# Ordering on the Pool engine between the causal multiscale pooling and the interleaved low-part weight splits

A Trainium2 kernel in raw Bass, reviewed for correctness before it was run.

## The reference

~~~python
import jax, jax.numpy as jnp
from jax import lax
import numpy as np
D_MODEL = 1024
BATCH = 1
SEQ = 256
DEPTH = 2
CHUNK = 64
Q_BLOCK = 2 * CHUNK
N_META = 16
HEAD_DIM = 64
ATT_W = D_MODEL // 2
ATT_HEADS = ATT_W // HEAD_DIM
CONV_W = D_MODEL // 4
CONV_K = 31
POOL_W = D_MODEL // 4
POOL_WINDOWS = (2, 4, 8, 16)
POOL_GROUPS = len(POOL_WINDOWS)
POOL_GROUP_W = POOL_W // POOL_GROUPS
N_BRANCH = 3
IN_W = 3 * ATT_W + ATT_HEADS + 2 * CONV_W + POOL_W + N_BRANCH * D_MODEL
D_FF = ((8 * D_MODEL // 3 + 127) // 128) * 128
N_EXPERTS = 8
TOP_K = 2
D_FF_EXPERT = 7 * D_MODEL // 2
N_DENSE = (DEPTH + 1) // 2
N_MOE = DEPTH // 2
NEG_INF = -1e30
kernel_name = "hybrid_fox_conformer_pool_moe_trunk"
def rms_norm(x, g, eps=1e-6):
    xf = x.astype(jnp.float32)
    y = xf * lax.rsqrt(jnp.mean(xf * xf, axis=-1, keepdims=True) + eps)
    return (y * g.astype(jnp.float32)).astype(x.dtype)
def layer_norm(x, g, b, eps=1e-5):
    xf = x.astype(jnp.float32)
    mu = jnp.mean(xf, axis=-1, keepdims=True)
    var = jnp.mean(jnp.square(xf - mu), axis=-1, keepdims=True)
    y = (xf - mu) * lax.rsqrt(var + eps)
    return (y * g.astype(jnp.float32) + b.astype(jnp.float32)).astype(x.dtype)
def swiglu(h, wg, wu, wd):
    return (jax.nn.silu(h @ wg) * (h @ wu)) @ wd
def forgetting_attention(q, k, v, F):
    B, H, L, hd = q.shape
    nb = -(-L // Q_BLOCK)
    Lp = nb * Q_BLOCK
    pad = Lp - L
    pad4 = ((0, 0), (0, 0), (0, pad), (0, 0))
    q, k, v = jnp.pad(q, pad4), jnp.pad(k, pad4), jnp.pad(v, pad4)
    F = jnp.pad(F, ((0, 0), (0, 0), (0, pad)))
    qb = q.reshape(B, H, nb, Q_BLOCK, hd).transpose(2, 0, 1, 3, 4)
    Fb = F.reshape(B, H, nb, Q_BLOCK).transpose(2, 0, 1, 3)
    kpos = jnp.arange(Lp)
    scale = HEAD_DIM ** -0.5
    def block(args):
        qi, Fi, i = args
        s = jnp.einsum('bhqd,bhkd->bhqk', qi, k, preferred_element_type=jnp.float32) * scale
        s = s + Fi[..., None] - F[:, :, None, :]
        qpos = i * Q_BLOCK + jnp.arange(Q_BLOCK)
        s = jnp.where(kpos[None, :] <= qpos[:, None], s, NEG_INF)
        p = jax.nn.softmax(s, axis=-1)
        return jnp.einsum('bhqk,bhkd->bhqd', p.astype(v.dtype), v)
    out = lax.map(block, (qb, Fb, jnp.arange(nb)))
    return out.transpose(1, 2, 0, 3, 4).reshape(B, H, Lp, hd)[:, :, :L]
def causal_depthwise_conv(u, w, b):
    y = lax.conv_general_dilated(
        u, w[:, None, :].astype(u.dtype), window_strides=(1,), padding=[(CONV_K - 1, 0)],
        dimension_numbers=('NWC', 'WIO', 'NWC'), feature_group_count=u.shape[-1])
    return y + b
def causal_multiscale_pool(p):
    B, L, C = p.shape
    cs = lax.cumsum(p.astype(jnp.float32), axis=1)
    cs0 = jnp.pad(cs, ((0, 0), (1, 0), (0, 0)))
    t = jnp.arange(L)
    outs = []
    for g, w in enumerate(POOL_WINDOWS):
        c = cs0[:, :, g * POOL_GROUP_W:(g + 1) * POOL_GROUP_W]
        upper = c[:, 1:]
        lower = jnp.pad(c[:, :L + 1 - w], ((0, 0), (w - 1, 0), (0, 0)))
        cnt = jnp.minimum(t + 1, w).astype(jnp.float32)
        outs.append((upper - lower) / cnt[None, :, None])
    return jnp.concatenate(outs, axis=-1).astype(p.dtype)
def mixer_block(hn, w_in, b_in, q_norm, k_norm, w_attn_o, conv_w, conv_b, conv_ln_g, conv_ln_b,
                w_conv_o, pool_w, pool_scale, w_pool_o, w_out):
    B, L, _ = hn.shape
    z = hn @ w_in + b_in
    sizes = [ATT_W, ATT_W, ATT_W, ATT_HEADS, 2 * CONV_W, POOL_W, N_BRANCH * D_MODEL]
    q, k, v, fgl, conv_in, pool_in, gate = jnp.split(z, np.cumsum(sizes)[:-1].tolist(), axis=-1)
    q = rms_norm(q.reshape(B, L, ATT_HEADS, HEAD_DIM), q_norm).transpose(0, 2, 1, 3)
    k = rms_norm(k.reshape(B, L, ATT_HEADS, HEAD_DIM), k_norm).transpose(0, 2, 1, 3)
    v = v.reshape(B, L, ATT_HEADS, HEAD_DIM).transpose(0, 2, 1, 3)
    F = lax.cumsum(jax.nn.log_sigmoid(fgl.astype(jnp.float32)), axis=1).transpose(0, 2, 1)
    att = forgetting_attention(q, k, v, F).transpose(0, 2, 1, 3).reshape(B, L, ATT_W)
    y_att = att @ w_attn_o
    a, g = jnp.split(conv_in, 2, axis=-1)
    u = a * jax.nn.sigmoid(g)
    u = causal_depthwise_conv(u, conv_w, conv_b)
    u = jax.nn.silu(layer_norm(u, conv_ln_g, conv_ln_b))
    y_conv = u @ w_conv_o
    pm = causal_multiscale_pool(pool_in) - pool_in
    pm = jnp.einsum('blgc,gcd->blgd', pm.reshape(B, L, POOL_GROUPS, POOL_GROUP_W), pool_w)
    pm = pm.reshape(B, L, POOL_W) * pool_scale
    y_pool = pm @ w_pool_o
    gts = jax.nn.sigmoid(gate).reshape(B, L, N_BRANCH, D_MODEL)
    m = gts[:, :, 0] * y_att + gts[:, :, 1] * y_conv + gts[:, :, 2] * y_pool
    return m @ w_out
def moe_swiglu(h, w_router, b_router, w_e_gate, w_e_up, w_e_down):
    B, L, D = h.shape
    hf = h.reshape(B * L, D)
    logits = (hf @ w_router).astype(jnp.float32) + b_router.astype(jnp.float32)
    top_v, top_i = lax.top_k(logits, TOP_K)
    gates = jax.nn.softmax(top_v, axis=-1)
    combine = jnp.sum(jax.nn.one_hot(top_i, N_EXPERTS, dtype=jnp.float32) * gates[..., None], axis=1)
    out = jnp.zeros((B * L, D), jnp.float32)
    for e in range(N_EXPERTS):
        y = swiglu(hf, w_e_gate[e], w_e_up[e], w_e_down[e])
        out = out + combine[:, e:e + 1] * y.astype(jnp.float32)
    return out.astype(h.dtype).reshape(B, L, D)
def setup_inputs(seed: int = 0) -> dict:
    key = jax.random.key(seed)
    ks = iter(jax.random.split(key, 32))
    nrm = lambda shape, s: jax.random.normal(next(ks), shape, jnp.float32) * s
    gain = lambda shape: 1.0 + nrm(shape, 0.02)
    return {
        "x": nrm((BATCH, SEQ, D_MODEL), 1.0),
        "meta": nrm((N_META, D_MODEL), 1.0),
        "norm_mix": gain((DEPTH, D_MODEL)),
        "w_in": nrm((DEPTH, D_MODEL, IN_W), D_MODEL ** -0.5),
        "b_in": nrm((DEPTH, IN_W), 0.02),
        "q_norm": gain((DEPTH, HEAD_DIM)),
        "k_norm": gain((DEPTH, HEAD_DIM)),
        "w_attn_o": nrm((DEPTH, ATT_W, D_MODEL), ATT_W ** -0.5),
        "conv_w": nrm((DEPTH, CONV_K, CONV_W), CONV_K ** -0.5),
        "conv_b": nrm((DEPTH, CONV_W), 0.02),
        "conv_ln_g": gain((DEPTH, CONV_W)),
        "conv_ln_b": nrm((DEPTH, CONV_W), 0.02),
        "w_conv_o": nrm((DEPTH, CONV_W, D_MODEL), CONV_W ** -0.5),
        "pool_w": nrm((DEPTH, POOL_GROUPS, POOL_GROUP_W, POOL_GROUP_W), POOL_GROUP_W ** -0.5),
        "pool_scale": gain((DEPTH, POOL_W)),
        "w_pool_o": nrm((DEPTH, POOL_W, D_MODEL), POOL_W ** -0.5),
        "w_out": nrm((DEPTH, D_MODEL, D_MODEL), D_MODEL ** -0.5),
        "norm_ffn": gain((DEPTH, D_MODEL)),
        "w_ff_gate": nrm((N_DENSE, D_MODEL, D_FF), D_MODEL ** -0.5),
        "w_ff_up": nrm((N_DENSE, D_MODEL, D_FF), D_MODEL ** -0.5),
        "w_ff_down": nrm((N_DENSE, D_FF, D_MODEL), D_FF ** -0.5),
        "w_router": nrm((N_MOE, D_MODEL, N_EXPERTS), D_MODEL ** -0.5),
        "b_router": nrm((N_MOE, N_EXPERTS), 0.01),
        "w_e_gate": nrm((N_MOE, N_EXPERTS, D_MODEL, D_FF_EXPERT), D_MODEL ** -0.5),
        "w_e_up": nrm((N_MOE, N_EXPERTS, D_MODEL, D_FF_EXPERT), D_MODEL ** -0.5),
        "w_e_down": nrm((N_MOE, N_EXPERTS, D_FF_EXPERT, D_MODEL), D_FF_EXPERT ** -0.5),
    }
def reference(x, meta, norm_mix, w_in, b_in, q_norm, k_norm, w_attn_o, conv_w, conv_b, conv_ln_g,
              conv_ln_b, w_conv_o, pool_w, pool_scale, w_pool_o, w_out, norm_ffn, w_ff_gate, w_ff_up,
              w_ff_down, w_router, b_router, w_e_gate, w_e_up, w_e_down):
    B = x.shape[0]
    h = jnp.concatenate([jnp.broadcast_to(meta[None].astype(x.dtype), (B, N_META, D_MODEL)), x], axis=1)
    for l in range(DEPTH):
        hn = rms_norm(h, norm_mix[l])
        h = h + mixer_block(hn, w_in[l], b_in[l], q_norm[l], k_norm[l], w_attn_o[l], conv_w[l], conv_b[l],
                            conv_ln_g[l], conv_ln_b[l], w_conv_o[l], pool_w[l], pool_scale[l], w_pool_o[l],
                            w_out[l])
        hn = rms_norm(h, norm_ffn[l])
        if l % 2 == 0:
            i = l // 2
            h = h + swiglu(hn, w_ff_gate[i], w_ff_up[i], w_ff_down[i])
        else:
            i = l // 2
            h = h + moe_swiglu(hn, w_router[i], b_router[i], w_e_gate[i], w_e_up[i], w_e_down[i])
    return h[:, N_META:]
_drawn_inputs = setup_inputs
def setup_inputs(seed=0):
    import zlib
    import numpy as np
    out = dict(_drawn_inputs(seed))
    spreads = {}
    factors = {'q_norm': 4.259,
     'k_norm': 3.847,
     'pool_scale': 2.718,
     'conv_b': 3.209,
     'conv_ln_g': 3.131,
     'conv_ln_b': 4.129,
     'b_router': 2.857}
    for name, (base, spread) in spreads.items():
        noise = np.random.default_rng([zlib.crc32(name.encode()), seed]).standard_normal(out[name].shape)
        drawn = base * np.exp(spread * noise) if base else spread * noise
        out[name] = __import__('jax').numpy.asarray(drawn.astype(out[name].dtype))
    for name, factor in factors.items():
        out[name] = (out[name] * factor).astype(out[name].dtype)
    return out
~~~

## The kernel before

This version failed with a data race:

~~~text
RaceCondition: Serialization hazard (Pool instruction with Q7 core 0 reading SBUF partitions 64-79 then Pool instruction with Q7 core 4 reading SBUF partitions 64-79): the earlier instruction is Pool instruction #35 and engine Pool is only synchronized with Pool instructions through #33 when the current instruction issues; two Q7 cores both reading, or both writing, the same 16 SBUF partitions at the same time can corrupt data and hang the Pool engine (seen on trn2 hardware). Make the Pool engine wait for the earlier instruction's completion before it issues the current one.
Earlier instruction:
I-884 :  PL TensorTensor out=[dt.float32@poolo_70_set+34816:[[544, 64], [1, 16]]] in=[dt.float32@psb_64_set+36880:[[576, 64], [1, 16]], dt.float32@rcnt_set+2048:[[32, 64], [1, 16]]] op=AluOpType.mult  update:S[pool_step]++1
Current instruction:
I-886 :  PL TensorTensor wait:S[block_high_part]>=9 out=[dt.float32r@w_lo_set+4096:[[6144, 128], [1, 2048]]] in=[dt.float32@raw_49_set+4096:[[14336, 128], [1, 2048]], dt.float32@w_hi_set+4096:[[6144, 128], [1, 2048]]] op=AluOpType.subtract  update:S[block_low_part]++1
~~~

Parts that the change does not touch are left out, as marked.

~~~python
from contextlib import ExitStack
import numpy as np
import concourse.bass as bass
from concourse import mybir
ALU = mybir.AluOpType
ACT = mybir.ActivationFunctionType
F32 = mybir.dt.float32
F32R = mybir.dt.float32r
I32 = mybir.dt.int32
U32 = mybir.dt.uint32
AX_X = mybir.AxisListType.X
P = 128
BANK = 512
BANKS = 8
def trunk_program(nc, x, meta, norm_mix, w_in, b_in, q_norm, k_norm, w_attn_o, conv_w, conv_b, conv_ln_g,
                  conv_ln_b, w_conv_o, pool_w, pool_scale, w_pool_o, w_out, norm_ffn, w_ff_gate, w_ff_up,
                  w_ff_down, w_router, b_router, w_e_gate, w_e_up, w_e_down, out):
    _, SEQ, D = x.shape
    META = meta.shape[0]
    DEPTH, _, IN_W = w_in.shape
    HD = q_norm.shape[1]
    ATT_W = w_attn_o.shape[1]
    HEADS = ATT_W // HD
    TAPS, CONV_W = conv_w.shape[1:]
    GROUPS, GW = pool_w.shape[1:3]
    POOL_W = GROUPS * GW
    D_FF = w_ff_gate.shape[2]
    EXPERTS, D_FE = w_e_gate.shape[1], w_e_gate.shape[3]
    L = META + SEQ
    assert DEPTH == 2 and SEQ == 2 * P and META == 16 and 2 * HD == P and 2 * GW == P
    KD = D // P
    QT = ATT_W // P
    CT = CONV_W // P
    PT_ = POOL_W // P
    GT = 3 * KD
    FT = D_FF // P
    ET = D_FE // P
    COL_F = 3 * ATT_W
    COL_CONV = COL_F + HEADS
    COL_POOL = COL_CONV + 2 * CONV_W
    COL_GATE = COL_POOL + POOL_W
    PAD_C = TAPS - 1
    PAD_P = 16
    EPS_RMS, EPS_LN = 1e-6, 1e-5
    NEG = -1e30
    TOK = [(0, META), (META, P), (META + P, P)]
    S_COL = {2: (0, L), 1: (L, META + P), 0: (L + META + P, META)}
    SW = L + META + P + META
    SLOTS = SEQ
    HB = 2048
# ... lines 51 to 76 left out
    RING = 3
    index = {b[0]: n for n, b in enumerate(blocks)}
    NB = len(blocks)
    RAW, SPLIT = 7, 3
    FB = ET // 4
    ESEQ = []
# ... lines 83 to 86 left out
    EB = len(ESEQ)
    epos = {b: n for n, b in enumerate(ESEQ)}
    assert EB % RAW == 0 and EB % SPLIT == 0
    MAX_JOBS = EXPERTS + 2 * SEQ // (P + 1)
    TABLE = MAX_JOBS + 1
    order = []
    GATES_F, GATES_H = 2, GT - 2 * HEADS
    QK_AFTER = [(0, 1), (2,), (3,), (4,), (5,), (6,), (7,), ()]
# ... lines 95 to 123 left out
    NU = len(order)
    F_PG, F_T, F_O = 2, 3, 3 + FB
    EF = F_O + 4
    U_PG, U_H, U_T, U_O = 2, 3, 4, 3 + 2 * FB
    EU = U_O + 4
    ctx = ExitStack()
    with ctx:
        def sb(name, shape, dt=F32):
            return ctx.enter_context(nc.sbuf_tensor(name, shape, dt))
        def sem(name):
            return ctx.enter_context(nc.semaphore(name))
        psum = [ctx.enter_context(nc.psum_tensor(f"bank{i}", [P, BANK], F32)) for i in range(BANKS)]
# ... lines 136 to 146 left out
        NA = 2 * KD + 3 * QT + 2 * CT + PT_ + GT + 3 * CT + PT_ + 2
        NT = TAPS * CT
# ... lines 149 to 258 left out
        block_high = sem("block_high_part")
        block_low = sem("block_low_part")
        hn_raw = sem("normed_whole")
        hn_high = sem("normed_high_part")
# ... lines 263 to 320 left out
        N_PAR = [15, 15 + 2]
# ... lines 322 to 338 left out
        C_MIX, C_FFN = 0, KD
        C_Q = 2 * KD
        C_K = C_Q + QT
        C_V = C_K + QT
        C_CONV = C_V + QT
        C_POOL = C_CONV + 2 * CT
        C_GATE = C_POOL + PT_
        C_CB = C_GATE + GT
        C_LG = C_CB + CT
        C_LB = C_LG + CT
        C_PS = C_LB + CT
        C_QN = C_PS + PT_
        C_KN = C_QN + 1
# ... lines 352 to 368 left out
            last_unit["ff_up", i] = ("ffu", 2 * i + 1)
        KB = (FT + 3) // 4
        for half in range(2):
            last_unit["ff_down", half, KB - 1] = ("ffd", 4 * half + 3)
            for k in range(KB - 1):
                down_used_at["ff_down", half, k] = half * (KB - 1) + k + 1
        def splittable(n):
            if n < SPLIT:
                return unit["x", (KD // 2, KD - 1, KD - 1)[n]] + 0.5
            name = blocks[n - SPLIT][0]
            if name in down_used_at:
                return unit["ffd", 4 * name[1]] - 1 + (name[2] + 1) / (KB + 1)
            return unit[last_unit[name]]
        def wait_used(eng, n):
            name = blocks[n][0]
            if name in down_used_at:
                eng.wait_ge(down_used, down_used_at[name])
            else:
                eng.wait_ge(psum_ready, unit[last_unit[name]] + 1)
        def free_unit(eng, name):
            n = unit[name]
            if n >= BANKS:
                eng.wait_ge(taken, n - BANKS + 1)
            return psum[n % BANKS]
        def ready_unit(eng, name):
            eng.wait_ge(psum_ready, unit[name] + 1)
            return psum[unit[name] % BANKS]
        def wait_taken(eng, name):
            eng.wait_ge(taken, unit[name] + 1)
        def wait_etaken(eng, e, u):
            eng.wait_ge(e_taken, e * EU + (u + 2))
        def wait_split_used(eng, job, b):
            eng.wait_ge(split_used, job * EB + (b + 1 + SPLIT))
        A_X, A_Y = 0, 2 + 2 * FB
        A_SILU = [2] + [2 * i + 1 for i in range(1, FB)]
        A_TURN = [2 * i + 4 for i in range(FB - 1)] + [1 + 2 * FB]
        EA = A_Y + 2
        def wait_scalar(eng, job, n):
            eng.wait_ge(e_scalar, job * EA + (n + 1))
        def residual(n, kt):
            return (("x", kt), ("out", 0, kt), ("ffd", kt), ("out", 1, kt))[n]
        def score_tiles(l):
            return (2, 1, 0) if l == 0 else (2, 1)
        def scored(l, h, n):
            return sum(len(score_tiles(i)) * HEADS for i in range(l)) + len(score_tiles(l)) * h + n
        class Steps:
            def __init__(self, eng, semaphore):
                self.eng, self.semaphore, self.n = eng, semaphore, 0
            def did(self, instruction):
                self.n += 1
                instruction.then_inc(self.semaphore, 1)
                return self.n
            def settle(self, n=None):
                self.eng.wait_ge(self.semaphore, self.n if n is None else n)
        def load_params(eng, l):
            r = rows[:, 2 * l, :]
            for at, src in ((C_MIX, norm_mix[l]), (C_FFN, norm_ffn[l]), (C_Q, b_in[l, 0:COL_F]),
                            (C_CONV, b_in[l, COL_CONV:IN_W]), (C_CB, conv_b[l]), (C_LG, conv_ln_g[l]),
                            (C_LB, conv_ln_b[l]), (C_PS, pool_scale[l])):
                v = src.rearrange("(r p) -> r p", p=P)
                eng.dma_start(r[at:at + v.shape[0], :], v).then_inc(s_par[l], 16)
            for at, src in ((C_QN, q_norm), (C_KN, k_norm)):
                eng.dma_start(r[at:at + 1, :].rearrange("o (b n) -> o b n", b=2), src[l:l + 1, :].unsqueeze(1).broadcast_to([1, 2, HD])).then_inc(s_par[l], 16)
            eng.dma_start(rows[0:NT, 2 * l + 1, :], conv_w[l].rearrange("k (c p) -> (k c) p", p=P)).then_inc(s_par[l], 16)
            eng.dma_start(bf_bc[:, l, :], b_in[l:l + 1, COL_F:COL_CONV].broadcast_to([P, HEADS])).then_inc(s_par[l], 16)
            eng.dma_start(wf[:, l], w_in[l][:, COL_F:COL_CONV].rearrange("(k p) n -> p k n", p=P)).then_inc(s_par[l], 16)
            eng.wait_ge(pw_zeroed, 1)
            for odd in range(2):
                b = GW * odd
                eng.dma_start(pw[b:b + GW, l, :, b:b + GW], pool_w[l].rearrange("(c h) i j -> h i c j", h=2)[odd]).then_inc(s_par[l], 16)
        block = ctx.enter_context(nc.Block())
        @block.sync
        def _(sp):
            sp.dma_start(xload, x[0].rearrange("(j p) n -> p j n", p=P)).then_inc(s_x, 16)
            sp.dma_start(mload, meta).then_inc(s_x, 16)
            for n, (name, src, k, cols_) in enumerate(blocks):
                if n >= RING:
                    sp.wait_ge(block_low, n - RING + 1)
                dst = block_shape(raw, n % RING, n).rearrange("p (k n) -> p k n", k=k)
                sp.dma_start(dst, src).then_inc(slot_full[n % RING], 16)
                if n == RING - 1:
                    load_params(sp, 0)
                if n == 2 * RING:
                    for l in range(1, DEPTH):
                        load_params(sp, l)
                    sp.dma_start(wr[:, :, :], w_router[0].rearrange("(k p) n -> p k n", p=P)).then_inc(s_par[1], 16)
                    sp.dma_start(br_bc[:, :], b_router.broadcast_to([P, EXPERTS])).then_inc(s_par[1], 16)
            def expert_block(e, b):
                kind, i, h = ESEQ[b]
                if kind == "d":
                    r = (2 * i + h) * 2 * P
                    src = w_e_down[0][bass.ds(e, 1), r:r + 2 * P, :].rearrange("a (k p) n -> p (a k) n", p=P)
                else:
                    w, r = (w_e_gate if kind == "g" else w_e_up), h * D // 2
                    src = w[0][bass.ds(e, 1), r:r + D // 2, i * BANK:(i + 1) * BANK].rearrange("a (k p) n -> p (a k) n", p=P)
                dst = raw[:, b % RAW, :].rearrange("p (k n) -> p k n", k=2 if kind == "d" else 4)
                sp.dma_start(dst, src).then_inc(landed[b % RAW], 16)
            for b in range(RAW):
                if b < RING:
                    sp.wait_ge(block_low, max(n for n in range(NB) if n % RING == b) + 1)
                elif b == RING:
                    sp.wait_ge(psum_ready, unit["out", DEPTH - 1, 0] + 1)
                expert_block(0, b)
            sp.wait_ge(psum_ready, unit["out", DEPTH - 1, KD - 1] + 1)
            sp.dma_start(gbc, norm_ffn[DEPTH - 1:DEPTH, :].broadcast_to([P, D])).then_inc(s_gbc, 16)
            sp.wait_ge(routed, 3)
            last = sp.value_load(n_jobs[0:1, 1:2], min_val=EXPERTS - 1, max_val=MAX_JOBS - 1)
            with sp.Fori(0, last) as job:
                e_up, e_down = (sp.value_load(job_table[0:1, 0, bass.ds(job, 1)], min_val=0, max_val=EXPERTS - 1) for _ in range(2))
                for b in range(RAW, EB):
                    sp.wait_ge(lo_ready, job * EB + (b - RAW + 1))
                    expert_block(e_down if ESEQ[b][0] == "d" else e_up, b)
                e1 = sp.value_load(job_table[0:1, 0, bass.ds(job + 1, 1)], min_val=0, max_val=EXPERTS - 1)
                for b in range(RAW):
                    sp.wait_ge(lo_ready, job * EB + (b + EB - RAW + 1))
                    expert_block(e1, b)
            for b in range(RAW, EB):
                sp.wait_ge(lo_ready, last * EB + (b - RAW + 1))
                expert_block(EXPERTS - 1, b)
            for n, (j, half) in enumerate((j, half) for j in range(2) for half in range(2)):
                wait_etaken(sp, last, U_O + n)
                sp.dma_start(out[0, j * P:(j + 1) * P, half * BANK:(half + 1) * BANK],
                             hacc[:, j, half * BANK:(half + 1) * BANK]).then_inc(s_out, 16)
            sp.wait_ge(s_out, 4 * 16)
        @block.gpsimd
        def _(pool):
            steps = Steps(pool, pool_step)
            pool.memset(ident[:, :], 0.0).then_inc(consts, 1)
            pool.memset(ones[:, :], 1.0).then_inc(consts, 1)
            pool.memset(mean_ones[:, :], 1.0 / CONV_W).then_inc(consts, 1)
            pool.memset(tri[:, :, :], 1.0).then_inc(consts, 1)
            pool.memset(upad[:, :, 0:PAD_C], 0.0).then_inc(consts, 1)
            pool.memset(ppad[:, :, 0:PAD_P], 0.0).then_inc(consts, 1)
            pool.iota(iota_i, pattern=[[1, SLOTS]], base=0, channel_multiplier=0).then_inc(consts, 1)
            pool.wait_ge(consts, 7)
            pool.affine_select(out=ident[:, :], in_=ident[:, :], compare_op=ALU.not_equal, fill=1.0, base=0,
                               pattern=[[-1, P]], channel_multiplier=1).then_inc(consts, 1)
            for i, (t0, _) in enumerate(TOK):
                pool.affine_select(out=tri[:, i, :], in_=tri[:, i, :], compare_op=ALU.is_ge, fill=0.0, base=-t0,
                                   pattern=[[1, L]], channel_multiplier=-1).then_inc(consts, 1)
            pool.tensor_copy(iota_f[:, :], iota_i).then_inc(consts, 1)
            def low_part(n):
                pool.wait_ge(block_high, n + 1)
                pool.tensor_tensor(block_shape(w_lo, n % SPLIT, n), block_shape(raw, n % RING, n),
                                   block_shape(w_hi, n % SPLIT, n).bitcast(F32), ALU.subtract).then_inc(block_low, 1)
            split = Splitter(low_part)
            for l in range(DEPTH):
                if l > 0:
                    split.before(("norm", l))
                    pool.wait_ge(psum_ready, unit["norm", l] + 1)
                steps.did(pool.memset(psa[:, :, 0:PAD_P], 0.0))
                steps.did(pool.memset(psb[:, :, 0:PAD_P], 0.0))
                split.before(("pool", l, PT_ - 1))
                wait_taken(pool, ("pool", l, PT_ - 1))
                def shifted(dst, src, n, tiles):
                    steps.settle()
                    steps.did(pool.tensor_tensor(dst[:, tiles, PAD_P:], src[:, tiles, PAD_P:],
                                                 src[:, tiles, PAD_P - n:PAD_P + L - n], ALU.add))
                split.before(("q", l, 0))
                shifted(psa, ppad, 1, slice(0, 2))
                shifted(psb, psa, 2, slice(0, 2))
                split.before(("q", l, 2))
                shifted(psa, psb, 4, slice(1, 2))
                shifted(psb, psa, 8, slice(1, 2))
                split.before(("k", l, 0))
                for g in range(GROUPS):
                    b, c, w = GW * (g % 2), g // 2, 2 ** (g + 1)
                    total = (psa, psb)[g % 2]
                    steps.settle()
                    steps.did(pool.tensor_scalar(poolo[b:b + GW, c, PAD_P:], total[b:b + GW, c, 2 * PAD_P:], 1.0 / w, None, ALU.mult))
                    if l == 0 and g == 0:
                        pool.wait_ge(rcnt_ready, 1)
                    steps.did(pool.tensor_tensor(poolo[b:b + GW, c, 0:PAD_P], total[b:b + GW, c, PAD_P:2 * PAD_P],
                                                 rcnt[b:b + GW, c, :], ALU.mult))
                    if g % 2:
                        split.before((("k", l, 2), ("v", l, 0))[g // 2])
                steps.settle()
                for c in range(PT_):
                    pool.tensor_tensor(poolo[:, c, :], poolo[:, c, :], ppad[:, c, PAD_P:], ALU.subtract).then_inc(pool_mix, 1)
                split.before(("fbc", l, HEADS - 1))
                wait_taken(pool, ("fbc", l, HEADS - 1))
                steps.did(pool.tensor_copy(fbm[:, :, S_COL[1][0]:S_COL[1][0] + S_COL[1][1]], fbm[:, :, 0:S_COL[1][1]]))
                steps.settle()
                steps.did(pool.tensor_copy(fbm[0:META, :, S_COL[0][0]:S_COL[0][0] + META], fbm[0:META, :, 0:META]))
                steps.settle()
                for j, n in ((0, META), (1, P), (2, P)):
                    c0 = S_COL[j][0] + S_COL[j][1] - n
                    v = fbm[0:n, :, c0:c0 + n]
                    if j > 0:
                        pool.wait_ge(fbm_ready, 3 * l + j)
                    pool.affine_select(out=v, in_=v, compare_op=ALU.is_ge, fill=-NEG, base=0,
                                       pattern=[[0, HEADS], [-1, n]], channel_multiplier=1).then_inc(fbm_ready, 1)
            split.before(None)
        @block.tensor
        def _(pe):
            def need(name):
                pe.wait_ge(block_low, index[name] + 1)
            def project(name, w, c0, rhs, kts, t0=0):
                bank = free_unit(pe, name)
                for kt in range(kts):
                    x_h, x_l = rhs(kt)
                    for n, (w_part, x) in enumerate(((w[0], x_h), (w[0], x_l), (w[1], x_h))):
                        mm = nc.tensor.matmul(bank[:, t0:L], w_part[:, kt, c0:c0 + P], x, start=(kt == 0 and n == 0), stop=(kt == kts - 1 and n == 2))
                mm.then_inc(psum_ready, 1)
            def projects(part, l, first, last, rhs, t0=0):
                for i in range(first, last):
                    if i % 2 == 0:
                        need((part, l, i // 2))
                    project((part, l, i), block_parts((part, l, i // 2)), i % 2 * P, rhs[0] if i == first else rhs[1], KD, t0)
            def norm_sum(name, k):
                bank = free_unit(pe, name)
                for kt in range(KD):
                    pe.wait_ge(sq_ready, k * KD + kt + 1)
                    mm = nc.tensor.matmul(bank[:, 0:L], ones[:, :], sq[:, kt, :], start=(kt == 0), stop=(kt == KD - 1))
                mm.then_inc(psum_ready, 1)
            pe.wait_ge(consts, 12)
            pe.wait_ge(zeroed, BANKS + 3)
            pe.wait_ge(s_x, 32)
            for kt in range(KD):
                bank = free_unit(pe, ("x", kt))
                c = slice(kt * P, (kt + 1) * P)
                nc.tensor.transpose(bank[:, 0:META], mload[:, c], ident[0:META, 0:META])
                for j in range(2):
                    tr = nc.tensor.transpose(bank[:, TOK[j + 1][0]:TOK[j + 1][0] + P], xload[:, j, c], ident[:, :])
                tr.then_inc(psum_ready, 1)
            def turn_params(l):
                pe.wait_ge(s_par[l], 16 * N_PAR[l])
                for n, height in ((2 * l, NA), (2 * l + 1, NT)):
                    bank = free_unit(pe, ("param", n))
                    nc.tensor.transpose(bank[:, 0:height], rows[0:height, n, :], ident[0:height, 0:height]).then_inc(psum_ready, 1)
            for l in range(DEPTH):
                t0 = tokens_of(l)
                norm_sum(("norm", l), 2 * l)
                if l == 0:
                    turn_params(0)
                def normed(kt):
                    return hn_hi[:, kt, :], hn_lo[:, kt, :]
                def wait_normed(kt):
                    pe.wait_ge(hn_ready, 2 * l * KD + kt + 1)
                    return normed(kt)
                projects("conv", l, 0, 2 * CT, (wait_normed, normed))
                projects("pool", l, 0, PT_, (normed, normed))
                for part in "qk":
                    projects(part, l, 0, QT, (normed, normed))
                projects("v", l, 0, 1, (normed, normed))
                bank = free_unit(pe, ("mean", l))
                for c in range(CT):
                    pe.wait_ge(conv_done, l * CT + c + 1)
                    mm = nc.tensor.matmul(bank[:, 0:L], mean_ones[:, :], cy[:, c, :], start=(c == 0), stop=(c == CT - 1))
                mm.then_inc(psum_ready, 1)
                if l == 0:
                    turn_params(1)
                projects("v", l, 1, QT, (normed, normed))
                bank = free_unit(pe, ("var", l))
                for c in range(CT):
                    pe.wait_ge(centred_sq, l * CT + c + 1)
                    mm = nc.tensor.matmul(bank[:, 0:L], mean_ones[:, :], csq[:, c, :], start=(c == 0), stop=(c == CT - 1))
                mm.then_inc(psum_ready, 1)
                for c in range(PT_):
                    bank = free_unit(pe, ("mix", l, c))
                    pe.wait_ge(pool_mix, l * PT_ + c + 1)
                    nc.tensor.matmul(bank[:, 0:L], pw[:, l, c, :], poolo[:, c, :], start=True, stop=True).then_inc(psum_ready, 1)
                bank = free_unit(pe, ("fg", l))
                for j, (a, n) in enumerate(TOK):
                    for kt in range(KD):
                        mm = nc.tensor.matmul(bank[0:n, j * HEADS:(j + 1) * HEADS], hn[:, kt, a:a + n], wf[:, l, kt, :],
                                              start=(kt == 0), stop=(kt == KD - 1))
                mm.then_inc(psum_ready, 1)
                for j, (a, n) in enumerate(TOK):
                    bank = free_unit(pe, ("vtok", l, j))
                    wait_taken(pe, ("v", l, QT - 1))
                    for i in range(QT):
                        tr = nc.tensor.transpose(bank[0:n, i * P:(i + 1) * P], vT[:, i, a:a + n], ident[:, :])
                    tr.then_inc(psum_ready, 1)
                def gate_tile(g):
                    rhs = lambda kt: (hn_hi[:, kt, t0:], hn_lo[:, kt, t0:])
                    projects("gate", l, g, g + 1, (rhs, rhs), t0)
                for g in range(GATES_H):
                    gate_tile(g)
                    for i in QK_AFTER[g]:
                        bank = free_unit(pe, ("qk_ms", l, i))
                        pe.wait_ge(qk_sq, l * 2 * QT + i + 1)
                        nc.tensor.matmul(bank[:, 0:L], head_ones[:, :], qk_squares[:, i, :], start=True, stop=True).then_inc(psum_ready, 1)
                    if g == GATES_F:
                        pe.wait_ge(ls_ready, l + 1)
                        bank = free_unit(pe, ("ftok", l))
                        for j, (a, n) in enumerate(TOK):
                            for i in range(j + 1):
                                m = TOK[i][1]
                                mm = nc.tensor.matmul(bank[0:n, j * HEADS:(j + 1) * HEADS], tri[0:m, i, a:a + n],
                                                      ls[0:m, i * HEADS:(i + 1) * HEADS], start=(i == 0), stop=(i == j))
                        mm.then_inc(psum_ready, 1)
                        bank = free_unit(pe, ("frow", l))
                        for i, (a, n) in enumerate(TOK):
                            mm = nc.tensor.matmul(bank[0:HEADS, 0:L], ls[0:n, i * HEADS:(i + 1) * HEADS], tri[0:n, i, :],
                                                  start=(i == 0), stop=(i == 2))
                        mm.then_inc(psum_ready, 1)
                    if g == GATES_F + 1:
                        for h in range(HEADS):
                            bank = free_unit(pe, ("fbc", l, h))
                            if h == 0:
                                wait_taken(pe, ("frow", l))
                            nc.tensor.matmul(bank[:, 0:L], ident[0:HEADS, h:h + 1].broadcast_to([HEADS, P]), frow[:, :],
                                             start=True, stop=True).then_inc(psum_ready, 1)
                def scores(h):
                    b, i = HD * (h % 2), h // 2
                    bank = free_unit(pe, ("s", l, h))
                    if h == 0:
                        pe.wait_ge(qk_ready, (l + 1) * 2 * QT)
                    for j in score_tiles(l):
                        a, n = TOK[j]
                        c0, keys = S_COL[j]
                        mm = nc.tensor.matmul(bank[0:n, c0:c0 + keys], qkT[b:b + HD, i, a:a + n], qkT[b:b + HD, QT + i, 0:keys],
                                              start=True, stop=True)
                    mm.then_inc(psum_ready, 1)
                def turn_probs(h):
                    s = sc[:, h % 2, :]
                    c2, c1, c0 = S_COL[2][0], S_COL[1][0], S_COL[0][0]
                    bank = free_unit(pe, ("pt", l, h))
                    pe.wait_ge(probs_ready, scored(l, h + 1, 0))
                    nc.tensor.transpose(bank[:, 0:P], s[:, c1 + META:c1 + META + P], ident[:, :])
                    nc.tensor.transpose(bank[:, P:2 * P], s[:, c2 + META:c2 + META + P], ident[:, :])
                    nc.tensor.transpose(bank[:, 2 * P:3 * P], s[:, c2 + META + P:c2 + L], ident[:, :]).then_inc(psum_ready, 1)
                    bank = free_unit(pe, ("ptm", l, h))
                    if l == 0:
                        nc.tensor.transpose(bank[0:META, 0:META], s[0:META, c0:c0 + META], ident[0:META, 0:META])
                    nc.tensor.transpose(bank[0:META, META:META + P], s[:, c1:c1 + META], ident[:, :])
                    nc.tensor.transpose(bank[0:META, META + P:L], s[:, c2:c2 + META], ident[:, :]).then_inc(psum_ready, 1)
                def values(h):
                    b, c = HD * (h % 2), slice(h * HD, (h + 1) * HD)
                    bank = free_unit(pe, ("pv", l, h))
                    wait_taken(pe, ("ptm", l, h))
                    nc.tensor.matmul(bank[b:b + HD, t0:L], vtok[0:META, 0, c], ptm[:, t0:L], start=True, stop=False)
                    nc.tensor.matmul(bank[b:b + HD, META:L], vtok[:, 1, c], pt[:, 0:2 * P], start=False, stop=False)
                    nc.tensor.matmul(bank[b:b + HD, META + P:L], vtok[:, 2, c], pt[:, 2 * P:3 * P], start=False,
                                     stop=True).then_inc(psum_ready, 1)
                for h in range(HEADS):
                    scores(h)
                    gate_tile(GATES_H + 2 * h)
                    if h > 0:
                        values(h - 1)
                    gate_tile(GATES_H + 2 * h + 1)
                    turn_probs(h)
                need(("conv_o", l))
                pe.wait_ge(conv_split, (l + 1) * CT)
                for d in range(KD):
                    project(("yc", l, d), block_parts(("conv_o", l)), d * P, lambda i: (conv_hi[:, i, t0:], conv_lo[:, i, t0:]), CT, t0)
                values(HEADS - 1)
                need(("pool_o", l))
                pe.wait_ge(pool_split, (l + 1) * PT_)
                for d in range(KD):
                    project(("yp", l, d), block_parts(("pool_o", l)), d * P, lambda i: (pool_hi[:, i, t0:], pool_lo[:, i, t0:]), PT_, t0)
# ... lines 721 to 859 left out
        def _(act_e):
# ... lines 861 to 881 left out
            for l in range(DEPTH):
# ... lines 883 to 907 left out
                steps.did(a_(fga[:, :], fg[:, :], ACT.Abs))
                steps.settle()
                steps.did(a_(fge[:, :], fga[:, :], ACT.Exp, scale=-1.0))
                steps.settle()
                a_(fgl[:, :], fge[:, :], ACT.Ln, bias=ones[:, 0:1]).then_inc(fg_log, 1)
                for i in range(2 * QT):
# ... lines 914 to 1001 left out
        def _(dve):
# ... lines 1003 to 1013 left out
            steps.did(v.memset(head_ones[:, :], 0.0))
            steps.settle()
            for b in range(2):
                v.memset(head_ones[b * HD:(b + 1) * HD, b * HD:(b + 1) * HD], 1.0).then_inc(zeroed, 1)
# ... lines 1018 to 1021 left out
            for g in range(GROUPS):
                b = GW * (g % 2)
                steps.did(v.tensor_scalar(rcnt[b:b + GW, g // 2, :], iota_f[b:b + GW, 0:PAD_P], 1.0, 2.0 ** (g + 1), ALU.add, ALU.min))
            steps.settle()
            v.reciprocal(rcnt[:, :, :], rcnt[:, :, :]).then_inc(rcnt_ready, 1)
            for kt in range(KD):
# ... lines 1028 to 1035 left out
            def norm(name, n, l, gain):
# ... lines 1037 to 1041 left out
                steps.did(v.reciprocal(rstd[:, 0, :], rms[:, 0, :]))
                steps.settle()
                for kt in range(KD + 1):
                    if kt < KD:
# ... lines 1046 to 1051 left out
            for l in range(DEPTH):
# ... lines 1053 to 1064 left out
                def taps(first, count):
                    for t in range(first, min(first + count, TAPS)):
                        for c in range(CT):
                            steps.settle(last[c])
                            if t == 0:
                                last[c] = steps.did(v.tensor_scalar(cy[:, c, :], upad[:, c, 0:L], tap(l, 0, c), pcol(l, C_CB + c),
# ... lines 1071 to 1098 left out
                steps.did(v.reciprocal(rstd[:, 1, :], rms[:, 1, :]))
                steps.settle()
                for c in range(CT):
                    v.scalar_tensor_tensor(cy[:, c, :], cy[:, c, :], pcol(l, C_LG + c), rstd[:, 1, :], ALU.mult, ALU.mult).then_inc(ln_scaled, 1)
# ... lines 1103 to 1114 left out
                def norm_qk(i):
# ... lines 1116 to 1118 left out
                    steps.did(v.reciprocal(rstd[:, i % 2, :], silu[:, i % 2, :]))
                    steps.settle()
                    v.scalar_tensor_tensor(qkT[:, i, :], qkT[:, i, :], qgain[:, i // QT:i // QT + 1], rstd[:, i % 2, :],
                                           ALU.mult, ALU.mult).then_inc(qk_ready, 1)
# ... lines 1123 to 1194 left out
                def low_mixed(d):
                    dve.wait_ge(m_high, l * KD + d + 1)
                    v.tensor_tensor(m_lo[:, d, t0:], mT[:, d, t0:], m_hi[:, d, t0:].bitcast(F32), ALU.subtract).then_inc(m_ready, 1)
                steps.settle()
                for d in range(KD):
                    gated("ya", 0, 2, d)
# ... lines 1201 to 1238 left out
            steps.did(v.reciprocal(srs[:, :], srt[:, :]))
            steps.settle()
            bank = ready_unit(dve, ("logit",))
            v.scalar_tensor_tensor(lg[:, 0, :], bank[:, 0:EXPERTS], srs[:, 0:1], br_bc[:, :], ALU.mult, ALU.add)
            frees(("logit",), v.scalar_tensor_tensor(lg[:, 1, :], bank[:, EXPERTS:2 * EXPERTS], srs[:, 1:2], br_bc[:, :], ALU.mult, ALU.add))
            wait_taken(dve, ("logit",))
            for j in range(2):
                steps.did(v.max(mx[:, j, :], lg[:, j, :]))
            steps.settle()
            v.tensor_tensor(gap[:, :], mx[:, :, 1], mx[:, :, 0], ALU.subtract).then_inc(gap_ready, 1)
            for j in range(2):
                steps.did(v.max_index(mi[:, j, :], mx[:, j, :], lg[:, j, :]))
            steps.settle()
            steps.did(v.tensor_copy(mif[:, :, :], mi[:, :, :]))
            steps.settle()
            for j in range(2):
                steps.did(v.tensor_scalar(oh0[:, j, :], iota_f[:, 0:EXPERTS], mif[:, j, 0:1], None, ALU.is_equal))
                steps.did(v.tensor_scalar(oh1[:, j, :], iota_f[:, 0:EXPERTS], mif[:, j, 1:2], None, ALU.is_equal))
            steps.settle()
            for j in range(2):
                v.tensor_tensor(mask[:, j, 0:EXPERTS], oh0[:, j, :], oh1[:, j, :], ALU.add).then_inc(mask_ready, 1)
            dve.wait_ge(pexp_ready, 1)
            steps.did(v.tensor_scalar(pden[:, :], pexp[:, :], 1.0, None, ALU.add))
            steps.settle()
            steps.did(v.reciprocal(pr0[:, :], pden[:, :]))
            steps.settle()
            steps.did(v.tensor_tensor(pr1[:, :], pexp[:, :], pr0[:, :], ALU.mult))
            for j in range(2):
                steps.did(v.tensor_scalar(comb[:, j, 0:EXPERTS], oh0[:, j, :], pr0[:, j:j + 1], None, ALU.mult))
            steps.settle()
            for j in range(2):
                v.scalar_tensor_tensor(comb[:, j, 0:EXPERTS], oh1[:, j, :], pr1[:, j:j + 1], comb[:, j, 0:EXPERTS], ALU.mult, ALU.add)\
# ... lines 1271 to 1274 left out
            for n in range(3):
                steps.settle()
                steps.did(v.tensor_tensor(cum[:, n + 1, EXPERTS:], cum[:, n, EXPERTS:], cum[:, n, EXPERTS - 2 ** n:2 * EXPERTS - 2 ** n], ALU.add))
            steps.settle()
            v.tensor_copy(n_jobs[:, 0:1], cum[:, 3, 2 * EXPERTS - 1:])
            v.tensor_scalar(n_jobs[:, 1:2], cum[:, 3, 2 * EXPERTS - 1:], -1.0, None, ALU.add).then_inc(routed, 1)
            steps.did(v.tensor_tensor(cmp[:, :, :], iota_f[:, 0:TABLE].unsqueeze(2).broadcast_to([P, TABLE, EXPERTS]),
                                      cum[:, 3, EXPERTS:].unsqueeze(1).broadcast_to([P, TABLE, EXPERTS]), ALU.is_ge))
            steps.settle()
            steps.did(v.tensor_reduce(jobf[:, 0, :], cmp[:, :, :], AX_X, ALU.add))
            steps.settle()
            steps.did(v.tensor_tensor(jobf[:, 1, 1:], jobf[:, 0, 1:], jobf[:, 0, 0:TABLE - 1], ALU.is_equal))
            steps.settle()
            v.tensor_copy(job_table[:, :, :], jobf[:, :, :]).then_inc(routed, 1)
            dve.wait_ge(s_gbc, 16)
# ... lines 1290 to 1341 left out
_INS = ["x", "meta", "norm_mix", "w_in", "b_in", "q_norm", "k_norm", "w_attn_o", "conv_w", "conv_b", "conv_ln_g",
        "conv_ln_b", "w_conv_o", "pool_w", "pool_scale", "w_pool_o", "w_out", "norm_ffn", "w_ff_gate", "w_ff_up",
        "w_ff_down", "w_router", "b_router", "w_e_gate", "w_e_up", "w_e_down"]
def kernel(**inputs):
# ... lines 1346 to 1349 left out
    for name in _INS:
        a = np.ascontiguousarray(inputs[name])
        arrays[f"in_{name}"] = a
        args.append(nc.dram_tensor(f"in_{name}", a.shape, mybir.dt.from_np(a.dtype), kind="ExternalInput").ap())
    out = nc.dram_tensor("out_y", inputs["x"].shape, F32, kind="ExternalOutput").ap()
# ... lines 1355 to 1358 left out
~~~

## The change

The Pool engine computes the windowed means of the pooling branch. Between window groups it also subtracts the high part from raw weight blocks, so that the TensorEngine's weights keep arriving. Odd groups work on partitions 64 to 127 and the weight splits on all 128, so different Q7 cores touch the same partitions. The change makes Pool wait for the group's instructions before the splits, and for the splits before the next group.

~~~diff
--- before.py
+++ after.py
@@ -540,9 +540,11 @@
                         pool.wait_ge(rcnt_ready, 1)
                     steps.did(pool.tensor_tensor(poolo[b:b + GW, c, 0:PAD_P], total[b:b + GW, c, PAD_P:2 * PAD_P],
                                                  rcnt[b:b + GW, c, :], ALU.mult))
                     if g % 2:
+                        steps.settle()
                         split.before((("k", l, 2), ("v", l, 0))[g // 2])
+                        pool.wait_ge(block_low, split.n)
                 steps.settle()
                 for c in range(PT_):
                     pool.tensor_tensor(poolo[:, c, :], poolo[:, c, :], ppad[:, c, PAD_P:], ALU.subtract).then_inc(pool_mix, 1)
                 split.before(("fbc", l, HEADS - 1))
~~~

## The check

The check is the build for the chip, then a run in the instruction-level simulator with its race detector on. The run must end, and the outputs must be finite and agree with the reference within bounds. The ways it can end:

A. it passes
B. a data race: two accesses to the same memory (SBUF, PSUM or DRAM) that nothing orders, a PSUM bank conflict among them
C. a semaphore race: a wait that different increments can meet, or an increment or clear that is not ordered with a wait and can change what the wait sees
D. deadlock or hang: instructions wait on each other for ever, whether the build finds the cycle, the simulator stops, or the run times out
E. NaN or inf turns up in an output or on the way
F. wrong values: finite, but they differ from the reference by more than the check allows
G. a read of memory that was never written or still holds another tile's data, or an access out of bounds
H. the build refuses the kernel: no space, an operand or instruction that the hardware rules do not allow, or a check of the builder such as low-precision accumulation
I. the chip stops the program with an error

## The review, before the run

**The reported hazard.** For g = 1, `b = GW * (g % 2)` is 64, so Q7 core 0 serves partitions 64-79. The next `low_part` covers 128 partitions, so core 4 serves 64-79. Pool was synchronised through #33, the last instruction of g = 0. Both g = 1 instructions, #34 and #35, were therefore open.

The new `steps.settle()` waits for `pool_step` to reach `steps.n`. Both instructions are counted through `steps.did`, so Pool is synchronised through #35 before `split.before(...)` issues anything. The reported pair is closed.

**The opposite direction, splits before a group at partition 64.**
- Before g = 1, the splits of `split.before(("k", l, 0))` are followed by g = 0, and g = 1 begins with `steps.settle()` on g = 0. The Trainium skill's "GPSIMD Engine Reference" says that a Pool instruction completes only when all eight cores are done, so this covers the older splits. The tool's "through #33" agrees.
- Before g = 3, the new `pool.wait_ge(block_low, split.n)` drains the splits. Then g = 2 runs on cores 0-3 in their own partitions, and g = 3 settles on g = 2.
- After g = 3, settle, splits and the `block_low` wait precede the `pool_mix` subtractions.

**Other Pool instructions.** The gpsimd block is shown whole. Memsets, `iota`, `shifted`, `low_part`, the `fbm` copies and every `affine_select` start at partition 0, so each core keeps its own partitions. Only g = 1 and g = 3 are displaced, and both now have waits on each side. Layer 1 runs the same code.

**Cross-core data.** g = 1 reads `psb[64:]`, written by cores 4-7 in `shifted`; a settle lies between. The `pool_mix` subtraction reads `poolo[64:]`, written by cores 0-3; settles lie between.

**Counts.** In the visible code `block_low` rises by one per `low_part(n)`, and only Pool raises it. The error text shows block n = 8 waiting for `block_high >= 9`, so after it `block_low` becomes 9. If `split.n` is the next block index, the wait asks for exactly the number issued. If no split was due, the wait is already met. `pool_step` is raised only through `Steps`, so a second settle at the loop top is harmless.

**Deadlock.** Each new wait is for instructions that Pool has already issued. `low_part` already held Pool in order at `block_high`, so no new dependence on another engine appears. SP and the TensorEngine still receive the same `block_low` increments.

**Semaphore race.** Several `low_part` increments could already be outstanding while `need(...)` waited on them, and that part of the run raised no complaint. The new wait is for the full count issued so far.

**Buffer reuse.** In layer 1, `poolo` is rewritten only after Pool waits for `psum_ready` of `("norm", 1)`, which follows the layer 0 `mix` matmuls in TensorEngine order. `psa` and `psb` are cleared after their readers have been settled.

**Values.** No operand changed. The window chain gives widths 2, 4, 8 and 16 from `psa`, `psb`, `psa`, `psb` on the right tiles. The first 16 columns use `rcnt`, guarded by `rcnt_ready`.

**fbm.** The copies go from columns 0:144 to 272:416 and from 0:16 to 416:432, with settles between. The selects at 416, 288 and 144 do not disturb an unfinished read.

**Least trust.** `Splitter` is in the omitted text. `split.n` must exist and equal the number of parts issued; a missing name stops the build and a count too high hangs Pool. The `Steps` class and the use of `SPLIT` and `RING` as block indices make the ordinary meaning likely. The second doubt is everything after the first failure: attention, layer 1 and the experts were not reached in the reported run, and much of that code is not shown.

Chances: A 0.75, B 0.09, C 0.03, D 0.04, E 0.01, F 0.04, G 0.01, H 0.02, I 0.01.

Forecast: A.

## The result

The version passed the check.

## Why

The printed pair of versions decides the main point. The earlier version stopped on a Pool serialization hazard. With two lines added, the program built, ran to its end with the race detector on, and agreed with the reference.

**The reported pair.** The earlier instruction writes at `poolo_70_set+34816` with a row of 544, and 64 × 544 = 34816. That is partition 64, tile 0, which is the `rcnt` multiply of g = 1. The current instruction waits for `block_high` at 9, so it is `low_part(8)`, over 128 partitions. The message says core 0 serves partitions 64-79 in the first and core 4 serves them in the second.

Pool was synchronised only through #33, and the hazard names #35. The added `steps.settle()` waits until `pool_step` reaches `steps.n`. Both g = 1 instructions are counted, because both go through `steps.did`. The wait stands before `split.before(...)`, so no split issues while g = 1 is open. g = 3 gets the same wait, in both layers.

A small slip would undo this. With the settle placed after `split.before(...)`, the reported pair would again have nothing between its halves. With the second of the two instructions sent outside `steps.did`, the wait would not cover it. Neither variant was run.

**Splits before a displaced group.** Before g = 1, the splits of `split.before(("k", l, 0))` come first, then g = 0, then the settle that opens g = 1. Before g = 3, `pool.wait_ge(block_low, split.n)` waits on the splits directly. g = 2 and the settle that opens g = 3 follow.

The tool's words "through #33" suggest that waiting for a later Pool instruction also covers earlier ones. On that reading the `block_low` wait repeats what g = 2 and its settle already give. A version without it was not run, so the need for that line is not settled.

**The count in the new wait.** In the visible code only `low_part` raises `block_low`, by one per block, on Pool itself. A value above the number already issued would leave Pool waiting for increments that only its own later code can give. The run ended, so `split.n` exists and never asked for more than was issued. The pass does not show that it equals that count, because a smaller value would merely wait for less.

**Data across cores.** g = 1 and g = 3 read `psb[64:]`, which `shifted` wrote with another mapping of cores, and `steps.settle()` lies between. The `pool_mix` subtraction reads `poolo[64:]` after the settles that follow g = 3. The Trainium skill, "GPSIMD Engine Reference", says that consecutive Pool instructions are no barrier between the Q7 cores, so these waits matter even within one engine.

**Values.** No operand changed. The chain leaves widths 2 and 4 in tile 0 of `psa` and `psb`, and widths 8 and 16 in tile 1, as `total` and `1.0 / w` expect.

The pass covers the attention, layer 1 and expert code that is left out above, but what orders each access there cannot be read from these lines.

## On a chip

The hazard message itself says that such an overlap can corrupt data and hang the Pool engine, and that this was seen on trn2 hardware, but no run above was on a chip. Whether the race detector knows every such overlap between Q7 cores, and whether the simulated activation functions carry the spline errors that the Trainium skill lists under "ScalarE: Activation LUTs", rests on nothing shown.

## The review in hindsight

The forecast was right. The deciding step was to place both g = 1 instructions under `steps.did`, so that "Pool is synchronised through #35 before `split.before(...)` issues anything", and then to check the opposite direction and the start partitions of the other Pool instructions. The list leaves out the `iota_f` copy and the `pool_mix` subtractions, which start at partition 0 too.

One point is incomplete. The review says that the `block_low` wait drains the splits before g = 3, but does not add that its own argument for g = 1, that a settle on the group between also covers older splits, applies to g = 2 as well. The same argument supports its sentence "If no split was due, the wait is already met", because the settle on the odd group comes after those older splits. The omission does not change the outcome.

Naming `Splitter` as the least trusted place was fair, since its lines are left out above and the meaning of `split.n` could only be inferred.

## What to carry to other kernels

On the Pool engine, note the start partition of each instruction: the tool message above has core 0 serving partitions 64-79 for an operand that starts at partition 64, and core 4 serving them for an operand that starts at partition 0. Where such instructions alternate, look for a completion wait in both directions, because program order on Pool does not hold the cores back. When a wait is added on a semaphore that the same engine raises, check that its value never exceeds the increments already issued, and that the wait stands before the instruction that it must hold back.
